# A change to a kernel

A Trainium2 kernel in Tile for eight cores. Each change is traced through the code before it is run; then its result is given, and at the end why.

## The inputs

From the reference program:

~~~python
D_MODEL = 2048
BATCH = 1
SEQ = 256
DEPTH = 1
HEAD_DIM = 64
N_Q_HEADS = 16
N_KV_HEADS = 4
Q_PER_KV = N_Q_HEADS // N_KV_HEADS
ATTN_WIDTH = N_Q_HEADS * HEAD_DIM
KV_WIDTH = N_KV_HEADS * HEAD_DIM
WINDOW = 128
BLOCK = 128
NUM_BUCKETS = 32
MAX_EXACT = NUM_BUCKETS // 2
MAX_DISTANCE = 128
CONV_CHANNELS = D_MODEL // 2
CONV_WIDTH = 31
D_FF = ((8 * D_MODEL + 3 * 256 - 1) // (3 * 256)) * 256
EPS = 1e-6
IN_SIZES = [ATTN_WIDTH, KV_WIDTH, KV_WIDTH, CONV_CHANNELS, CONV_CHANNELS, D_MODEL, D_MODEL]
IN_WIDTH = sum(IN_SIZES)
IN_SPLITS = [int(s) for s in np.cumsum(IN_SIZES)[:-1]]
N_MOD = 6
kernel_name = "hybrid_swa_sink_conformer_conv_gated_block"
_drawn_inputs = setup_float32
def setup_float32(seed: int = 0) -> dict:
    key = jax.random.key(0)
    ks = jax.random.split(key, 24)
    nrm = lambda k, shape, s: jax.random.normal(k, shape, jnp.float32) * s
    d = D_MODEL
    return {
        "x": nrm(ks[0], (BATCH, SEQ, d), 1.0),
        "c": nrm(ks[1], (BATCH, d), 1.0),
        "w_ada": nrm(ks[2], (DEPTH, d, N_MOD * d), 0.5 * d ** -0.5),
        "b_ada": nrm(ks[3], (DEPTH, N_MOD * d), 0.02),
        "norm_mix_g": 1.0 + nrm(ks[4], (DEPTH, d), 0.02),
        "w_in": nrm(ks[5], (DEPTH, d, IN_WIDTH), d ** -0.5),
        "q_norm_g": 1.0 + nrm(ks[6], (DEPTH, HEAD_DIM), 0.02),
        "k_norm_g": 1.0 + nrm(ks[7], (DEPTH, HEAD_DIM), 0.02),
        "attn_sinks": nrm(ks[8], (DEPTH, N_Q_HEADS), 0.5),
        "rel_bias": nrm(ks[9], (NUM_BUCKETS, N_Q_HEADS), 0.5),
        "w_attn_out": nrm(ks[10], (DEPTH, ATTN_WIDTH, d), ATTN_WIDTH ** -0.5),
        "conv_w": nrm(ks[11], (DEPTH, CONV_WIDTH, CONV_CHANNELS), CONV_WIDTH ** -0.5),
        "conv_b": nrm(ks[12], (DEPTH, CONV_CHANNELS), 0.02),
        "conv_ln_g": 1.0 + nrm(ks[13], (DEPTH, CONV_CHANNELS), 0.02),
        "conv_ln_b": nrm(ks[14], (DEPTH, CONV_CHANNELS), 0.02),
        "w_conv_out": nrm(ks[15], (DEPTH, CONV_CHANNELS, d), CONV_CHANNELS ** -0.5),
        "w_mix_out": nrm(ks[16], (DEPTH, d, d), d ** -0.5),
        "norm_ffn_g": 1.0 + nrm(ks[17], (DEPTH, d), 0.02),
        "w_ffn_in": nrm(ks[18], (DEPTH, d, 2 * D_FF), d ** -0.5),
        "w_ffn_out": nrm(ks[19], (DEPTH, D_FF, d), D_FF ** -0.5),
    }
def setup_float32(seed=0):
    import zlib
    import numpy as np
    out = dict(_drawn_inputs(seed))
    spreads = {}
    factors = {'b_ada': 2.994,
     'norm_mix_g': 8.0,
     'q_norm_g': 8.0,
     'k_norm_g': 8.0,
     'attn_sinks': 139.947,
     'rel_bias': 3.959,
     'conv_b': 8.0,
     'conv_ln_g': 29.52,
     'conv_ln_b': 30.882,
     'norm_ffn_g': 8.0}
    for name, (base, spread) in spreads.items():
        noise = np.random.default_rng([zlib.crc32(name.encode()), seed]).standard_normal(out[name].shape)
        drawn = base * np.exp(spread * noise) if base else spread * noise
        out[name] = __import__('jax').numpy.asarray(drawn.astype(out[name].dtype))
    for name, factor in factors.items():
        out[name] = (out[name] * factor).astype(out[name].dtype)
    return out
def setup_inputs():
    return {k: jnp.asarray(v).astype(jnp.bfloat16) for k, v in setup_float32(0).items()}
~~~

## The kernel

This version passes the check below. Parts that the changes do not touch are left out, as marked.

~~~python
import math
import numpy as np
import ml_dtypes
import concourse.bass as bass
import concourse.tile as tile
from concourse import mybir
F32 = mybir.dt.float32
BF = mybir.dt.bfloat16
ACT = mybir.ActivationFunctionType
ALU = mybir.AluOpType
AX = mybir.AxisListType
D = 2048
NCORE = 8
FF = 5632
FS = FF // NCORE
EPS = 1e-6
ALL8 = ("core_a", "core_b", "hbm")
NEG = -1e30
def input_shard_spec():
    last2 = (None, ALL8)
    return {
        "norm_mix_g": last2,
        "norm_ffn_g": last2,
        "attn_sinks": last2,
        "rel_bias": last2,
        "conv_w": (None, None, ALL8),
        "conv_b": last2,
        "conv_ln_g": last2,
        "conv_ln_b": last2,
# ... lines 30 to 52 left out
def kernel(tc, ins, outs):
    nc = tc.nc
    out = outs[0]
    pe, dve, act, pool, sp = nc.tensor, nc.vector, nc.scalar, nc.gpsimd, nc.sync
    groups = [list(range(NCORE))]
    cbf = _constants()
    cbf_d = nc.inline_tensor(cbf, name="cbf")
    fscr = nc.dram_tensor("fscr", [2, 384], BF)
    with (
        tc.sbuf_pool(name="wp", bufs=1) as wp,
        tc.sbuf_pool(name="ap", bufs=1) as ap,
        tc.sbuf_pool(name="tp", bufs=2) as tp,
        tc.psum_pool(name="pp", bufs=6) as pp,
        tc.psum_pool(name="ps", bufs=2) as ps,
    ):
        pid = sp.partition_id()
        inflight = []
        def stream(dst, src):
            ins_ = sp.dma_start(out=dst, in_=src)
            if len(inflight) >= 4:
                tc.add_manual_dep(
                    ins_.ins, inflight[-4].ins.name,
                    mybir.DependencyInfo(mybir.DependencyClass.Sync, mybir.DependencyReason.DATA),
                    reason="stream depth",
                )
            inflight.append(ins_)
        def kview(src, rows0, rows):
            return src[rows0:rows0 + rows, :].rearrange("(k p) c -> p k c", p=128)
        ada_off = {1: 0, 0: 8192, 2: 61440, 4: 69632, 3: 77824, 5: 69632}
# ... lines 82 to 101 stand in the diff
            act.activation(ja[:], xf[:, t, 0:1024], ACT.Square, accum_out=st[:, t, 0:1])
# ... lines 103 to 120 stand in the diff
        ada_src = ins["w_ada"][0]
        def load_ada(s):
            for k4 in range(4):
                stream(wada[s][:, 4 * k4:4 * k4 + 4, :],
                       kview(ada_src[:, bass.ds(pid * 256 + s * D, 256)], 512 * k4, 512))
        wcab = wp.tile([128, 16, 256], BF, name="wcab", offset=16384)
        wqkv = wp.tile([128, 16, 256], BF, name="wqkv", offset=24576)
        diag = wp.tile([128, 31, 128], BF, name="diag", offset=32768)
        wg = [wp.tile([128, 16, 256], BF, name=f"wg{i}", offset=45056 + 8192 * i) for i in range(2)]
        wco = wp.tile([128, 8, 256], BF, name="wco", offset=86016)
        wao = wp.tile([128, 8, 256], BF, name="wao", offset=90112)
# ... lines 132 to 137 stand in the diff
                stream(wcab[:, 4 * k4:4 * k4 + 4, 128 * j:128 * j + 128],
                       kview(win[:, bass.ds(pid * 128 + c0, 128)], 512 * k4, 512))
        sp.dma_start(out=xs[:], in_=ins["x"][0][:, bass.ds(pid * 256, 256)].rearrange("(t p) c -> p t c", p=128))
        for k4 in range(4):
            stream(wqkv[:, 4 * k4:4 * k4 + 4, 0:128], kview(win[:, bass.ds(pid * 128, 128)], 512 * k4, 512))
            if k4 % 2 == 1:
                for j, c0 in enumerate((1024, 1280)):
                    stream(wqkv[:, 4 * k4 - 4:4 * k4 + 4, 128 + 64 * j:192 + 64 * j],
                           kview(win[:, bass.ds((pid // 2) * 64 + c0, 64)], 512 * k4 - 512, 1024))
        for i, c0 in enumerate((3584, 5632)):
            for k4 in range(4):
                stream(wg[i][:, 4 * k4:4 * k4 + 4, :], kview(win[:, bass.ds(pid * 256 + c0, 256)], 512 * k4, 512))
        def stream_mid():
            for s in (2, 4, 3):
                wada[s] = wp.tile([128, 16, 256], BF, name=f"wada{s}", offset=ada_off[s])
            for w, nm in ((wco, "w_conv_out"), (wao, "w_attn_out")):
                for k4 in range(2):
                    stream(w[:, 4 * k4:4 * k4 + 4, :], kview(ins[nm][0], 512 * k4, 512))
            load_ada(2)
            for k4 in range(4):
                stream(wmix[:, 4 * k4:4 * k4 + 4, :], kview(ins["w_mix_out"][0], 512 * k4, 512))
            load_ada(4)
            load_ada(3)
        def stream_ffn():
            wfi_t = wp.tile([128, 16, 2, 704], BF, name="wfi", offset=0)
            wfi = ins["w_ffn_in"][0]
            for c0, cn in ((0, 384), (384, 320)):
                for k2 in range(8):
                    for i in range(2):
                        stream(wfi_t[:, 2 * k2:2 * k2 + 2, i, c0:c0 + cn],
                               kview(wfi[:, bass.ds(pid * FS + (i * FF + c0), cn)], 256 * k2, 256))
            return wfi_t
        def stream_ffn_out():
            wada[5] = wp.tile([128, 16, 256], BF, name="wada5", offset=ada_off[5])
            load_ada(5)
            wfo = wp.tile([128, 6, 8, 256], BF, name="wfo", offset=45056)
            wfo_src = ins["w_ffn_out"][0].rearrange("(r f) c -> f r c", r=8)
            for j in range(5):
                for r4 in range(2):
                    stream(wfo[:, j, 4 * r4:4 * r4 + 4, :], wfo_src[128 * j:128 * j + 128, 4 * r4:4 * r4 + 4, :])
            for e in range(2):
                stream(wfo[64 * e:64 * e + 64, 5, :, :], wfo_src[640:704, :, :])
            return wfo
        ab = ap.tile([128, 4], F32, name="ab")
        aball = ap.tile([128, 8, 4], F32, name="aball")
        h16 = ap.tile([128, 16, 256], BF, name="h16")
        srow = ap.tile([1, 512], F32, name="srow")
        sall = ap.tile([8, 512], F32, name="sall")
        usend = ap.tile([128, 256], BF, name="usend")
        uall = ap.tile([128, 8, 256], BF, name="uall")
        asend = ap.tile([128, 256], BF, name="asend")
        aall = ap.tile([128, 8, 256], BF, name="aall")
        msend = [ap.tile([128, 256], BF, name=f"msend{h}") for h in range(2)]
# ... lines 191 to 198 stand in the diff
        gall += [uall[:], aall[:], mall[0][:], mall[1][:]]
        osend = [ap.tile([128, 256], BF, name=f"osend{t}") for t in range(2)]
        xflat = x1all[:].rearrange("p r k f -> p (r k f)")
        oall = [xflat[:, 2048 * t:2048 * t + 2048].rearrange("p (r f) -> p r f", r=8) for t in range(2)]
        identb = cb[:, 0:128]
        antib = cb[:, 128:256]
# ... lines 205 to 212 stand in the diff
        dve.memset(cmean[:, 0:1], 1.0 / 1024)
        dve.memset(cmean[:, 1:2], 1.0 / 2048)
        upad = ap.tile([128, 286], BF, name="upad")
        pool.memset(upad[:], 0.0)
        dve.memset(rb[32:33, :], 1.0)
        rinvb = ap.tile([128, 257], F32, name="rinvb")
        dve.memset(rinvb[:], 1.0)
# ... lines 220 to 227 stand in the diff
                nsem[0] += 1
# ... lines 229 to 255 stand in the diff
                    for k in range(16):
                        pe.matmul(pm[:, hf:hf + 1], wada[s][:, k, 128 * hf:128 * hf + 128], cact[:, k:k + 1],
                                  start=(k == 0), stop=(k == 15))
                return pm
            mods = ap.tile([128, 6, 2], F32, name="mods")
            def add_bias(s, pm):
# ... lines 262 to 279 stand in the diff
            for k in range(16):
                sc_, sh_ = aball[:, k // 2, k % 2:k % 2 + 1], aball[:, k // 2, 2 + k % 2:3 + k % 2]
                if k % 3 == 2:
                    act.activation(h16[:, k, :], xnT[:, k, :], ACT.Identity, bias=sh_, scale=sc_)
                else:
# ... lines 285 to 324 stand in the diff
            dve.tensor_copy(brow[:], pb[:])
            pool.dma_start(out=fscr[:, :], in_=brow[:])
            bias = ap.tile([128, 2, 256], BF, name="bias")
            for h in range(2):
                v = fscr[h:h + 1, 0:1]
                toe = bass.AP(tensor=v.tensor, offset=v.offset, ap=[[1, 128], [1, 256]])
                pool.dma_start(out=bias[:, h, :], in_=toe)
            xTp = ps.tile([128, 2, 256], BF, name="xTp", tag="sm")
            for kk in range(2):
                for t in range(2):
                    pe.transpose(xTp[:, kk, 128 * t:128 * t + 128], xs[:, t, 128 * kk:128 * kk + 128], identb)
            xT = ap.tile([128, 2, 256], F32, name="xT")
            act.copy(xT[:], xTp[:])
            tg = ap.tile([128, 2, 512], F32, name="tg")
            pg = [pp.tile([128, 512], F32, name=f"pg{i}", tag="acc") for i in range(2)]
            def gate(i, k0, k1):
                for kk, k in [(q // 16, q % 16) for q in range(2 * k0, 2 * k1)]:
                    pe.matmul(pg[i][:, 256 * kk:256 * kk + 256], wg[i][:, k, 128 * kk:128 * kk + 128], hT(k),
                              start=(k == 0), stop=(k == 15))
                if k1 == 16:
                    act.activation(tg[:, i, :], pg[i][:], ACT.Tanh, scale=0.5)
            vb = ap.tile([128, 2, 64], BF, name="vb")
            ssq = ap.tile([128, 2, 3], F32, name="ssq")
            for t in range(2):
# ... lines 349 to 358 stand in the diff
            dve.tensor_copy(snf[:], snk[:])
            nsnf = ap.tile([128, 2], F32, name="nsnf")
            dve.tensor_scalar(nsnf[:], snk[:], -1.0, None, op0=ALU.mult)
            qk = []
            for t in range(2):
                q_ = tp.tile([128, 256], F32, name="qk")
                dve.tensor_tensor(q_[:, 0:128].rearrange("p (h d) -> p h d", d=64), pq[t][:, 0:128].rearrange("p (h d) -> p h d", d=64),
                                  rq[:, t, 0:2].rearrange("p (h o) -> p h o", o=1).to_broadcast([128, 2, 64]), op=ALU.mult)
# ... lines 367 to 383 stand in the diff
                s_ = [pp.tile([128, 256], F32, name=f"sc{b}{h}", tag="acc") for h in range(2)]
                for h in range(2):
                    pe.matmul(s_[h][:, 0:nk], qT[64 * h:64 * h + 64, 128 * b:128 * b + 128], kT[64 * h:64 * h + 64, 0:nk],
                              start=True, stop=False)
# ... lines 388 to 394 stand in the diff
                u2 = slice(2 * b, 2 * b + 2)
                for h in range(2):
# ... lines 397 to 402 stand in the diff
                for h in range(2):
                    pr[b, h] = tp.tile([128, 256], F32, name="pr", bufs=4)
                    act.activation(pr[b, h][:, 0:nk], sc[b][h][:, 0:nk], ACT.Exp, bias=mx[:, 1, 2 * b + h:2 * b + h + 1],
                                   accum_out=mx[:, 3, 2 * b + h:2 * b + h + 1])
                if b == 0:
                    act.activation(mx[:, 4, :], mx[:, 2, :], ACT.Exp)
            prb = {}
            for b in range(2):
                nk = 128 * (b + 1)
                u2 = slice(2 * b, 2 * b + 2)
                dve.tensor_tensor(mx[:, 3, u2], mx[:, 3, u2], mx[:, 4, u2], op=ALU.add)
                dve.reciprocal(mx[:, 0, u2], mx[:, 3, u2])
# ... lines 415 to 432 stand in the diff
                for h in range(2):
                    for i in range(b + 1):
# ... lines 435 to 444 stand in the diff
                for i in range(b + 1):
                    for h in range(2):
                        pe.matmul(pa[64 * h:64 * h + 64, 128 * b:128 * b + 128], vb[:, i, :], prT[b][:, h, 128 * i:128 * i + 128],
# ... lines 448 to 517 stand in the diff
                n_ = tp.tile([128, 258], F32, name="fn", bufs=4)
                dve.tensor_tensor(n_[:, 0:257], p_[:], rinvb[:], op=ALU.mult)
                return n_
            def tok2(t_, p0, n):
                return t_[p0:p0 + n, :].rearrange("p (h t) -> p h t", t=129)[:, :, 0:128]
            def activate(j, gn, un, n, u0):
                sg = tp.tile([128, 258], F32, name="sg")
                act.activation(sg[0:n, 0:257], gn[0:n, 0:257], ACT.Silu, bias=gn[0:n, 128:129])
                for o0 in ((0,) if n == 128 else (0, 64)):
                    dve.scalar_tensor_tensor(gsend[j][o0:o0 + n, :].rearrange("p (h t) -> p h t", t=128), tok2(un, u0, n),
                                             un[u0:u0 + n, 128:129], tok2(sg, 0, n), op0=ALU.add, op1=ALU.mult)
                gather(gall[j], gsend[j][:], "R p f -> S p R f")
            def ffn_group(js):
                acc = {}
                for j in js:
                    for i in range(2 if j < 5 else 1):
                        acc[j, i] = pp.tile([128, 257], F32, name="pf", tag="acc")
                def mm(j, i, k):
                    rhs = x1all[:, k // 2, k % 2, :]
                    if j < 5:
                        pe.matmul(acc[j, i][:], wfi_t[:, k, i, 128 * j:128 * j + 128], rhs, start=(k == 0), stop=(k == 15))
                    else:
                        for q in range(2):
                            pe.matmul(acc[j, 0][64 * q:64 * q + 64, :], wfi_t[:, k, q, 640:704], rhs, start=(k == 0), stop=(k == 15))
# ... lines 542 to 547 stand in the diff
                            mm(j, i, k)
                    if j < 5:
                        gn = scaled(acc[j, 0])
                        un = scaled(acc[j, 1])
                        activate(j, gn, un, 128, 0)
                    else:
                        gn = scaled(acc[j, 0])
                        activate(j, gn, gn, 64, 64)
            ffn_group((0, 1, 2))
            ffn_group((3, 4, 5))
            add_bias(5, modulation(5, "pm5"))
            gdg = ap.tile([128, 2, 128], F32, name="gdg")
            for kk in range(2):
                dve.tensor_scalar(gdg[:, kk, :], identf, mods[:, 5, kk:kk + 1], None, op0=ALU.mult)
            pgt = ps.tile([128, 256], F32, name="pgt", tag="sm")
            pe.matmul(pgt[:], onesf[:], gdg[:].rearrange("p a b -> p (a b)"), start=True, stop=True)
            gtb = ap.tile([128, 256], F32, name="gtb")
            act.copy(gtb[:], pgt[:])
            x1n = ap.tile([128, 2, 256], F32, name="x1n")
            for t in range(2):
                px = ps.tile([128, 256], F32, name="px", tag="sm")
                for kk in range(2):
# ... lines 570 to 592 stand in the diff
~~~

## The check

Each version is built for the chip and then run in the instruction-level simulator with its race detector on. The run must end, and the outputs must be finite and agree with the reference within bounds. A version can fail by a data race, a semaphore race, a deadlock, NaN or inf, wrong values, a read of memory that it has not written, or a refusal by the build. The simulator fills memory that was never written with NaN and refuses most reads of bytes that still belong to an earlier tile. Tile gives a tile its slot at its first write; tiles of one tag take their slots in the order in which the code first writes them, while other ready work may be reordered; a deadlock over slots is found when the kernel is built. The race detector takes semaphore waits and drains, with what follows from them, as order. Queue order serves between TensorE's matmuls and transposes, except in the row-tile case below; on another engine it does not order a compute instruction's write after an earlier compute instruction's read, whatever the distance. It also counts as data races, when nothing orders them, two engines on one PSUM bank and 32-partition quadrant, reads included; two matmuls from different row tiles of one tiling mode into one bank and quadrant; and two Pool instructions in which different Q7 cores both read or both write the same 16 partitions, the cores being counted from each operand's start partition. A wait on an engine's compute instruction covers its earlier compute instructions. Most reads of SBUF or PSUM bytes last written under another tensor's name are refused, padding included.

## Change 1, to the kernel above

~~~diff
--- before.py
+++ after.py
@@ -82,20 +82,22 @@
         xf = wp.tile([128, 2, 2048], BF, name="xf", offset=77824)
         xnT = wp.tile([128, 16, 256], BF, name="xnT", offset=61440)
         xsrc = ins["x"][0].rearrange("(t p) c -> t p c", p=128)
-        for t in range(2):
-            for q in range(2):
-                sp.dma_start(out=xf[:, t, 1024 * q:1024 * q + 1024], in_=xsrc[t, :, 1024 * q:1024 * q + 1024])
-        P1 = ap.tile([32, 128], BF, name="P1")
-        P2 = ap.tile([36, 128], BF, name="P2")
+        sp.dma_start(out=xf[:, 0, 0:1024], in_=xsrc[0, :, 0:1024])
+        sp.dma_start(out=xf[:, 0, 1024:2048], in_=xsrc[0, :, 1024:2048])
+        sp.dma_start(out=xf[:, 1, :], in_=xsrc[1])
+        onesf = ap.tile([128, 128], F32, name="onesf")
+        dve.memset(onesf[:], 1.0)
+        warm = ap.tile([128, 1], F32, name="warm")
+        act.activation(warm[:], onesf[:, 0:1], ACT.Square)
+        P1 = ap.tile([20, 128], BF, name="P1")
+        PB = ap.tile([12, 128], BF, name="PB")
+        P2 = ap.tile([34, 128], BF, name="P2")
+        P3 = ap.tile([2, 128], BF, name="P3")
         act.dma_start(out=P1[0:16, :], in_=ins["c"].rearrange("o (k p) -> (o k) p", p=128))
         cb = ap.tile([128, 640], BF, name="cb")
         act.dma_start(out=cb[:, 0:128], in_=cbf_d[:, 0:128])
-        act.dma_start(out=P1[28:30, :], in_=ins["norm_mix_g"].rearrange("o (k p) -> (o k) p", p=128))
-        act.dma_start(out=P1[30:32, :], in_=ins["norm_ffn_g"].rearrange("o (k p) -> (o k) p", p=128))
-        sp.dma_start(
-            out=P1[16:28, :],
-            in_=ins["b_ada"].rearrange("o (s d) -> (o s) d", s=6)[:, bass.ds(pid * 256, 256)].rearrange("s (h p) -> s h p", p=128),
-        )
+        act.dma_start(out=P1[16:18, :], in_=ins["norm_mix_g"].rearrange("o (k p) -> (o k) p", p=128))
+        act.dma_start(out=P1[18:20, :], in_=ins["norm_ffn_g"].rearrange("o (k p) -> (o k) p", p=128))
         st = ap.tile([128, 2, 2], F32, name="st")
         for t in range(2):
             ja = tp.tile([128, 1024], BF, name="junk")
@@ -103,18 +105,19 @@
             jd = tp.tile([128, 1024], BF, name="junk")
             dve.scalar_tensor_tensor(jd[:], xf[:, t, 1024:2048], 1.0, xf[:, t, 1024:2048], op0=ALU.mult, op1=ALU.mult,
                                      accum_out=st[:, t, 1:2])
-        act.dma_start(out=P2[0:31, :], in_=ins["conv_w"][0])
-        act.dma_start(out=P2[31:32, :], in_=ins["conv_b"][:, :])
-        act.dma_start(out=P2[32:33, :], in_=ins["conv_ln_g"][:, :])
-        act.dma_start(out=P2[33:34, :], in_=ins["conv_ln_b"][:, :])
-        for h in range(2):
-            act.dma_start(out=P2[34:35, 64 * h:64 * h + 64], in_=ins["q_norm_g"][:, :])
-            act.dma_start(out=P2[35:36, 64 * h:64 * h + 64], in_=ins["k_norm_g"][:, :])
+        pool.dma_start(out=P2[0:31, :], in_=ins["conv_w"][0])
+        pool.dma_start(out=P2[31:32, :], in_=ins["conv_b"][:, :])
+        pool.dma_start(out=P2[32:33, :], in_=ins["conv_ln_g"][:, :])
+        pool.dma_start(out=P2[33:34, :], in_=ins["conv_ln_b"][:, :])
         rb = ap.tile([33, 2], BF, name="rb")
-        act.dma_start(out=rb[0:32, :], in_=ins["rel_bias"][:, :], allow_slow_non_contiguous=True)
         snk = ap.tile([128, 2], BF, name="snk")
-        act.dma_start(out=snk[:], in_=ins["attn_sinks"][0:1, :].to_broadcast([128, 2]))
-        act.dma_start(out=cb[:, 128:640], in_=cbf_d[:, 128:640])
+        def late_params():
+            for h in range(2):
+                act.dma_start(out=P3[0:1, 64 * h:64 * h + 64], in_=ins["q_norm_g"][:, :])
+                act.dma_start(out=P3[1:2, 64 * h:64 * h + 64], in_=ins["k_norm_g"][:, :])
+            act.dma_start(out=cb[:, 128:640], in_=cbf_d[:, 128:640])
+            act.dma_start(out=rb[0:32, :], in_=ins["rel_bias"][:, :], allow_slow_non_contiguous=True)
+            act.dma_start(out=snk[:], in_=ins["attn_sinks"][0:1, :].to_broadcast([128, 2]))
         cf = ap.tile([128, 128], F32, name="cf")
         xs = ap.tile([128, 2, 256], BF, name="xs")
         wada = {s: wp.tile([128, 16, 256], BF, name=f"wada{s}", offset=ada_off[s]) for s in (1, 0)}
@@ -132,6 +135,10 @@
         wmix = wp.tile([128, 16, 256], BF, name="wmix", offset=94208)
         win = ins["w_in"][0]
         load_ada(1)
+        sp.dma_start(
+            out=PB[:],
+            in_=ins["b_ada"].rearrange("o (s d) -> (o s) d", s=6)[:, bass.ds(pid * 256, 256)].rearrange("s (h p) -> s h p", p=128),
+        )
         load_ada(0)
         for k4 in range(4):
             for j, c0 in enumerate((1536, 2560)):
@@ -191,8 +198,9 @@
         mall = [ap.tile([128, 8, 256], BF, name=f"mall{h}") for h in range(2)]
         x1send = ap.tile([128, 2, 257], BF, name="x1send")
         x1all = ap.tile([128, 8, 2, 257], BF, name="x1all")
-        r1row = [ap.tile([1, 128], F32, name=f"r1row{h}") for h in range(2)]
-        r1all = [ap.tile([8, 128], F32, name=f"r1all{h}") for h in range(2)]
+        r1row = ap.tile([1, 256], F32, name="r1row")
+        r1all = ap.tile([8, 256], F32, name="r1all")
+        sqx = ap.tile([128, 2, 256], F32, name="sqx")
         gsend = [ap.tile([128, 256], BF, name=f"gsend{j}") for j in range(6)]
         hflat = h16[:].rearrange("p r f -> p (r f)")
         gall = [hflat[:, 2048 * i:2048 * i + 2048].rearrange("p (r f) -> p r f", r=8) for i in range(2)]
@@ -205,8 +213,6 @@
         hotb = cb[0:33, 256:640]
         identf = cf[:, :]
         dve.tensor_copy(cf[:], identb)
-        onesf = ap.tile([128, 128], F32, name="onesf")
-        dve.memset(onesf[:], 1.0)
         mhalf = ap.tile([128, 8], F32, name="mhalf")
         pool.memset(mhalf[:], -0.5)
         cmean = ap.tile([8, 2], F32, name="cmean")
@@ -220,8 +226,8 @@
         def rsqrt_pool(dst, src, n, nm):
             pool.tensor_tensor(dst, src, mhalf[:, 0:n], op=ALU.pow)
         shared = [aball[:], h16[:], sall[:], uall[:], aall[:], mall[0][:], mall[1][:], x1all[:],
-                  r1all[0][:], r1all[1][:]]
-        with tc.collective(replica_groups=groups, shared_outs=shared, sems=18) as cc:
+                  r1all[:]]
+        with tc.collective(replica_groups=groups, shared_outs=shared, sems=17) as cc:
             nsem = [0]
             def gather(o, i, pat):
                 s = cc.sems[nsem[0]]
@@ -229,27 +235,46 @@
                 inc = cc.remote_dma_broadcast_einops(o, i, remote_sem=s, repeat=pat)
                 cc.wait_inc(s, inc, acquire=[o])
             ms = ap.tile([128, 2], F32, name="ms")
-            dve.tensor_tensor(ms[:], st[:, :, 0], st[:, :, 1], op=ALU.add)
-            dve.tensor_scalar(ms[:], ms[:], 1.0 / D, EPS, op0=ALU.mult, op1=ALU.add)
             rin = ap.tile([128, 2], F32, name="rin")
-            rsqrt_pool(rin[:], ms[:], 2, "rin")
             for t in range(2):
-                dve.tensor_scalar(xf[:, t, :], xf[:, t, :], rin[:, t:t + 1], None, op0=ALU.mult)
-            ptp = ps.tile([128, 32], BF, name="ptp", tag="sm")
-            pe.transpose(ptp[:], P1[:], identb[0:32, 0:32])
+                dve.tensor_tensor(ms[:, t:t + 1], st[:, t, 0:1], st[:, t, 1:2], op=ALU.add)
+                dve.tensor_scalar(ms[:, t:t + 1], ms[:, t:t + 1], 1.0 / D, EPS, op0=ALU.mult, op1=ALU.add)
+                rsqrt_pool(rin[:, t:t + 1], ms[:, t:t + 1], 1, "rin")
+                for q in range(2):
+                    hs = slice(1024 * q, 1024 * q + 1024)
+                    dve.tensor_scalar(xf[:, t, hs], xf[:, t, hs], rin[:, t:t + 1], None, op0=ALU.mult)
+            ptp = ps.tile([128, 20], BF, name="ptp", tag="sm")
+            pe.transpose(ptp[:], P1[:], identb[0:20, 0:20])
             PT = ap.tile([128, 68], F32, name="PT")
-            dve.tensor_copy(PT[:, 0:32], ptp[:])
+            dve.tensor_copy(PT[:, 0:16], ptp[:, 0:16])
+            dve.tensor_copy(PT[:, 28:32], ptp[:, 16:20])
             th = ap.tile([128, 16], F32, name="th")
             act.activation(th[:], PT[:, 0:16], ACT.Tanh, scale=0.5)
             dve.scalar_tensor_tensor(th[:], th[:], 1.0, PT[:, 0:16], op0=ALU.add, op1=ALU.mult)
             cact = ap.tile([128, 16], BF, name="cact")
             dve.tensor_scalar(cact[:], th[:], 0.5, None, op0=ALU.mult)
+            late_params()
             for t in range(2):
                 for q in range(2):
                     tq = pp.tile([128, 8, 128], BF, name="tq", tag="acc")
                     for k in range(8):
                         pe.transpose(tq[:, k, :], xf[:, t, 128 * (8 * q + k):128 * (8 * q + k) + 128], identb)
                     (dve.tensor_copy if q == 0 else act.copy)(xnT[:, 8 * q:8 * q + 8, 128 * t:128 * t + 128], tq[:])
+            ptp2 = ps.tile([128, 34], BF, name="ptpb", tag="sm")
+            pe.transpose(ptp2[:], P2[:], identb[0:34, 0:34])
+            dve.tensor_copy(PT[:, 32:66], ptp2[:])
+            convw = ap.tile([128, 31], F32, name="convw")
+            dve.tensor_scalar(convw[:], PT[:, 32:63], 0.5, None, op0=ALU.mult)
+            lnh = ap.tile([128, 2], F32, name="lnh")
+            dve.tensor_scalar(lnh[:], PT[:, 64:66], 0.5, None, op0=ALU.mult)
+            def taps(eng, j0, j1):
+                for j in range(j0, j1):
+                    if eng is act:
+                        act.activation(diag[:, j, :], identb, ACT.Copy, scale=convw[:, j:j + 1])
+                    else:
+                        eng.tensor_scalar(diag[:, j, :], identb, convw[:, j:j + 1], None, op0=ALU.mult)
+            taps(act, 12, 19)
+            taps(dve, 0, 6)
             def modulation(s, nm):
                 pm = ps.tile([128, 2], F32, name=nm, tag="sm")
                 for hf in range(2):
@@ -262,18 +287,22 @@
                 dve.tensor_tensor(mods[:, s, :], pm[:], PT[:, 16 + 2 * s:18 + 2 * s], op=ALU.add)
             def scale_of(dst, s, g0):
                 dve.scalar_tensor_tensor(dst, mods[:, s, :], 1.0, PT[:, g0:g0 + 2], op0=ALU.add, op1=ALU.mult)
-            add_bias(1, modulation(1, "pm1"))
+            pm1 = modulation(1, "pm1")
+            ptb = ps.tile([128, 12], BF, name="ptb", tag="sm")
+            pe.transpose(ptb[:], PB[:], identb[0:12, 0:12])
+            dve.tensor_copy(PT[:, 16:28], ptb[:])
+            add_bias(1, pm1)
             scale_of(ab[:, 0:2], 1, 28)
             pm0 = modulation(0, "pm0")
             dve.tensor_tensor(ab[:, 2:4], pm0[:], PT[:, 16:18], op=ALU.add)
             gather(aball[:], ab[:], "R p f -> S p R f")
-            ptp2 = ps.tile([128, 36], BF, name="ptpb", tag="sm")
-            pe.transpose(ptp2[:], P2[:], identb[0:36, 0:36])
-            dve.tensor_copy(PT[:, 32:68], ptp2[:])
-            convw = ap.tile([128, 31], F32, name="convw")
-            dve.tensor_scalar(convw[:], PT[:, 32:63], 0.5, None, op0=ALU.mult)
-            lnh = ap.tile([128, 2], F32, name="lnh")
-            dve.tensor_scalar(lnh[:], PT[:, 64:66], 0.5, None, op0=ALU.mult)
+            taps(pool, 19, 31)
+            pwarm = pp.tile([128, 512], F32, name="pwarm", tag="acc")
+            for i in range(6):
+                pe.matmul(pwarm[:], upad[:, 0:128], xnT[:, 0:2, :].rearrange("p k t -> p (k t)"), start=True, stop=True)
+            ptq = ps.tile([128, 2], BF, name="ptq", tag="sm")
+            pe.transpose(ptq[:], P3[:], identb[0:2, 0:2])
+            dve.tensor_copy(PT[:, 66:68], ptq[:])
             qg = ap.tile([128, 1], F32, name="qg")
             dve.tensor_scalar(qg[:], PT[:, 66:67], 0.125, None, op0=ALU.mult)
             kg = PT[:, 67:68]
@@ -285,40 +314,33 @@
                     dve.tensor_scalar(h16[:, k, :], xnT[:, k, :], sc_, sh_, op0=ALU.mult, op1=ALU.add)
             def hT(k):
                 return h16[:, k, :]
-            dsplit = [0] * 15 + [1] * 8 + [2] * 8
-            for j in range(31):
-                if dsplit[j] == 0:
-                    dve.tensor_scalar(diag[:, j, :], identb, convw[:, j:j + 1], None, op0=ALU.mult)
-                elif dsplit[j] == 1:
-                    act.activation(diag[:, j, :], identb, ACT.Copy, scale=convw[:, j:j + 1])
-                else:
-                    pool.tensor_scalar(diag[:, j, :], identb, convw[:, j:j + 1], None, op0=ALU.mult)
+            taps(dve, 6, 12)
             stream_mid()
             pc = [pp.tile([128, 256], F32, name=f"pc{j}", tag="acc") for j in range(2)]
             for k in range(16):
                 for j in range(2):
                     pe.matmul(pc[j][:], wcab[:, k, 128 * j:128 * j + 128], hT(k), start=(k == 0), stop=(k == 15))
-            pq = [pp.tile([128, 256], F32, name=f"pq{t}", tag="acc") for t in range(2)]
-            def qkv(k0, k1):
-                for k in range(k0, k1):
-                    for t in range(2):
-                        pe.matmul(pq[t][:], hT(k)[:, 128 * t:128 * t + 128], wqkv[:, k, :], start=(k == 0), stop=(k == 15))
             tb = tp.tile([128, 256], F32, name="tb")
             act.activation(tb[:], pc[1][:], ACT.Tanh, scale=0.5)
             dve.scalar_tensor_tensor(upad[:, 30:286], tb[:], 1.0, pc[0][:], op0=ALU.add, op1=ALU.mult)
-            qkv(0, 8)
             pv = pp.tile([128, 256], F32, name="pv", tag="acc")
+            pq = [pp.tile([128, 256], F32, name=f"pq{t}", tag="acc") for t in range(2)]
+            def qkv(t, k0, k1):
+                for k in range(k0, k1):
+                    pe.matmul(pq[t][:], hT(k)[:, 128 * t:128 * t + 128], wqkv[:, k, :], start=(k == 0), stop=(k == 15))
+            qkv(0, 0, 8)
             for j in range(31):
                 pe.matmul(pv[:], diag[:, j, :], upad[:, j:j + 256], start=(j == 0), stop=(j == 30))
             vs = ap.tile([128, 512], F32, name="vs")
             cbias = PT[:, 63:64]
             act.activation(vs[:, 0:256], pv[:], ACT.Identity, bias=cbias)
             act.activation(vs[:, 256:512], pv[:], ACT.Square, bias=cbias)
-            qkv(8, 16)
+            qkv(0, 8, 16)
             pst = ps.tile([1, 512], F32, name="pst", tag="sm")
             pe.matmul(pst[:], onesf[:, 0:1], vs[:], start=True, stop=True)
             dve.tensor_copy(srow[:], pst[:])
             gather(sall[:], srow[:], "R p f -> S (R p) f")
+            qkv(1, 0, 16)
             pb = ps.tile([2, 384], F32, name="pb", tag="sm")
             pe.matmul(pb[:], rb[:], hotb, start=True, stop=True)
             brow = ap.tile([2, 384], BF, name="brow")
@@ -349,10 +371,10 @@
                 sq = tp.tile([128, 192], F32, name="sq")
                 act.activation(sq[:], pq[t][:, 0:192], ACT.Square)
                 dve.tensor_reduce(ssq[:, t, :], sq[:].rearrange("p (g d) -> p g d", d=64), axis=AX.X, op=ALU.add)
-            ssf = ssq[:].rearrange("p t g -> p (t g)")
-            dve.tensor_scalar(ssf, ssf, 1.0 / 64, EPS, op0=ALU.mult, op1=ALU.add)
             rq = ap.tile([128, 2, 3], F32, name="rq")
-            rsqrt_pool(rq[:].rearrange("p t g -> p (t g)"), ssf, 6, "rq")
+            for t in range(2):
+                dve.tensor_scalar(ssq[:, t, :], ssq[:, t, :], 1.0 / 64, EPS, op0=ALU.mult, op1=ALU.add)
+                rsqrt_pool(rq[:, t, :], ssq[:, t, :], 3, "rq")
             for t in range(2):
                 act.copy(vb[:, t, :], pq[t][:, 192:256])
             snf = ap.tile([128, 2], F32, name="snf")
@@ -367,17 +389,31 @@
                 for h in range(2):
                     dve.tensor_scalar(q_[:, 128 + 64 * h:192 + 64 * h], pq[t][:, 128:192], rq[:, t, 2:3], None, op0=ALU.mult)
                 qk.append(q_)
-            gate(0, 0, 16)
+            gate(0, 0, 8)
             qkT = []
             for i, gn_ in ((1, kg), (0, qg[:])):
                 pt = ps.tile([128, 256], F32, name="pqk", tag="sm")
                 for t in range(2):
                     pe.transpose(pt[:, 128 * t:128 * t + 128], qk[t][:, 128 * (i):128 * i + 128], identf)
                 d_ = ap.tile([128, 256], F32, name=f"qkT{i}")
-                dve.tensor_scalar(d_[:], pt[:], gn_, None, op0=ALU.mult)
+                if i == 1:
+                    act.activation(d_[:], pt[:], ACT.Copy, scale=gn_)
+                else:
+                    dve.tensor_scalar(d_[:], pt[:], gn_, None, op0=ALU.mult)
                 qkT.append(d_)
             kT, qT = qkT
-            gate(1, 0, 4)
+            pcol = pp.tile([128, 4], F32, name="pcol", tag="acc")
+            for i in range(4):
+                pe.matmul(pcol[:, i:i + 1], sall[:, 128 * i:128 * i + 128], cmean[:, 0:1], start=True, stop=True)
+            lcol = ap.tile([128, 4], F32, name="lcol")
+            dve.tensor_copy(lcol[:], pcol[:])
+            lv = ap.tile([128, 4], F32, name="lv")
+            dve.tensor_tensor(lv[:, 0:2], lcol[:, 0:2], lcol[:, 0:2], op=ALU.mult)
+            dve.tensor_tensor(lv[:, 0:2], lcol[:, 2:4], lv[:, 0:2], op=ALU.subtract)
+            dve.tensor_scalar(lv[:, 0:2], lv[:, 0:2], 0.0, EPS, op0=ALU.max, op1=ALU.add)
+            lr = ap.tile([128, 4], F32, name="lr")
+            rsqrt_pool(lr[:, 0:2], lv[:, 0:2], 2, "lr")
+            gate(0, 8, 12)
             sc = []
             for b in range(2):
                 nk = 128 * (b + 1)
@@ -388,7 +424,7 @@
                 for h in range(2):
                     pe.matmul(s_[h][:, 0:nk], antib, bias[:, h, 256 - nk:256], start=False, stop=True)
                 sc.append(s_)
-            gate(1, 4, 8)
+            gate(0, 12, 16)
             mx = ap.tile([128, 5, 4], F32, name="mx")
             for b in range(2):
                 nk = 128 * (b + 1)
@@ -397,6 +433,13 @@
                     dve.tensor_reduce(mx[:, 0, 2 * b + h:2 * b + h + 1], sc[b][h][:, 0:nk], axis=AX.X, op=ALU.max)
                 dve.scalar_tensor_tensor(mx[:, 1, u2], mx[:, 0, u2], -1.0, nsnf[:], op0=ALU.mult, op1=ALU.min)
                 dve.tensor_tensor(mx[:, 2, u2], mx[:, 1, u2], snf[:], op=ALU.add)
+            dve.scalar_tensor_tensor(lr[:, 2:4], lcol[:, 0:2], -1.0, lr[:, 0:2], op0=ALU.mult, op1=ALU.mult)
+            ldg = ap.tile([128, 4, 128], F32, name="ldg")
+            for i in range(4):
+                dve.tensor_scalar(ldg[:, i, :], identf, lr[:, i:i + 1], None, op0=ALU.mult)
+            pln = ps.tile([128, 512], F32, name="pln", tag="sm")
+            pe.matmul(pln[:], onesf[:], ldg[:].rearrange("p a b -> p (a b)"), start=True, stop=True)
+            gate(1, 0, 4)
             pr = {}
             for b in range(2):
                 nk = 128 * (b + 1)
@@ -415,18 +458,15 @@
                 for h in range(2):
                     prb[b, h] = tp.tile([128, 256], BF, name="prb", bufs=4)
                     dve.tensor_scalar(prb[b, h][:, 0:nk], pr[b, h][:, 0:nk], mx[:, 0, 2 * b + h:2 * b + h + 1], None, op0=ALU.mult)
-            pcol = ps.tile([128, 4], F32, name="pcol", tag="sm")
-            for i in range(4):
-                pe.matmul(pcol[:, i:i + 1], sall[:, 128 * i:128 * i + 128], cmean[:, 0:1], start=True, stop=True)
-            lcol = ap.tile([128, 4], F32, name="lcol")
-            dve.tensor_copy(lcol[:], pcol[:])
-            lv = ap.tile([128, 4], F32, name="lv")
-            dve.tensor_tensor(lv[:, 0:2], lcol[:, 0:2], lcol[:, 0:2], op=ALU.mult)
-            dve.tensor_tensor(lv[:, 0:2], lcol[:, 2:4], lv[:, 0:2], op=ALU.subtract)
-            dve.tensor_scalar(lv[:, 0:2], lv[:, 0:2], 0.0, EPS, op0=ALU.max, op1=ALU.add)
-            lr = ap.tile([128, 4], F32, name="lr")
-            rsqrt_pool(lr[:, 0:2], lv[:, 0:2], 2, "lr")
-            gate(1, 8, 12)
+            z = ap.tile([128, 256], F32, name="z")
+            dve.scalar_tensor_tensor(z[:], vs[:, 0:256], lnh[:, 0:1], pln[:, 0:256], op0=ALU.mult, op1=ALU.mult)
+            dve.scalar_tensor_tensor(z[:], pln[:, 256:512], lnh[:, 0:1], z[:], op0=ALU.mult, op1=ALU.add)
+            tz = ap.tile([128, 256], F32, name="tz")
+            act.activation(tz[:], z[:], ACT.Tanh, bias=lnh[:, 1:2])
+            dve.tensor_scalar(z[:], z[:], lnh[:, 1:2], None, op0=ALU.add)
+            dve.scalar_tensor_tensor(usend[:], tz[:], 1.0, z[:], op0=ALU.add, op1=ALU.mult)
+            gather(uall[:], usend[:], "R p f -> S p R f")
+            gate(1, 4, 12)
             prT = {}
             for b in range(2):
                 ptp2 = ps.tile([128, 2, 256], BF, name="ptp2", tag="sm")
@@ -435,10 +475,6 @@
                         pe.transpose(ptp2[:, h, 128 * i:128 * i + 128], prb[b, h][:, 128 * i:128 * i + 128], identb)
                 prT[b] = tp.tile([128, 2, 256], BF, name="prT")
                 dve.tensor_copy(prT[b][:, :, 0:128 * (b + 1)], ptp2[:, :, 0:128 * (b + 1)])
-            dve.scalar_tensor_tensor(lr[:, 2:4], lcol[:, 0:2], -1.0, lr[:, 0:2], op0=ALU.mult, op1=ALU.mult)
-            ldg = ap.tile([128, 4, 128], F32, name="ldg")
-            for i in range(4):
-                dve.tensor_scalar(ldg[:, i, :], identf, lr[:, i:i + 1], None, op0=ALU.mult)
             gate(1, 12, 16)
             pa = pp.tile([128, 256], F32, name="pa", tag="acc")
             for b in range(2):
@@ -448,70 +484,73 @@
                                   start=(i == 0), stop=(i == b))
             act.copy(asend[:], pa[:])
             gather(aall[:], asend[:], "R p f -> S p R f")
-            pln = ps.tile([128, 512], F32, name="pln", tag="sm")
-            pe.matmul(pln[:], onesf[:], ldg[:].rearrange("p a b -> p (a b)"), start=True, stop=True)
-            z = ap.tile([128, 256], F32, name="z")
-            dve.tensor_tensor(z[:], vs[:, 0:256], pln[:, 0:256], op=ALU.mult)
-            dve.tensor_tensor(z[:], z[:], pln[:, 256:512], op=ALU.add)
-            dve.tensor_scalar(z[:], z[:], lnh[:, 0:1], lnh[:, 1:2], op0=ALU.mult, op1=ALU.add)
-            tz = ap.tile([128, 256], F32, name="tz")
-            act.activation(tz[:], z[:], ACT.Tanh)
-            dve.scalar_tensor_tensor(usend[:], tz[:], 1.0, z[:], op0=ALU.add, op1=ALU.mult)
-            gather(uall[:], usend[:], "R p f -> S p R f")
+            pyc = pp.tile([128, 2, 256], F32, name="pyc", tag="acc")
+            for kk in range(2):
+                for r in range(8):
+                    pe.matmul(pyc[:, kk, :], wco[:, r, 128 * kk:128 * kk + 128], uall[:, r, :], start=(r == 0), stop=(r == 7))
+            mc = ap.tile([128, 2, 256], F32, name="mc")
+            dve.scalar_tensor_tensor(mc[:], tg[:, 1, :].rearrange("p (k t) -> p k t", t=256), 1.0, pyc[:], op0=ALU.add, op1=ALU.mult)
             add_bias(2, modulation(2, "pm2"))
             gt2 = ap.tile([128, 2], F32, name="gt2")
             dve.tensor_scalar(gt2[:], mods[:, 2, :], 0.5, None, op0=ALU.mult)
-            for hf in range(2):
-                tok = slice(128 * hf, 128 * hf + 128)
-                for kk in range(2):
-                    fs = slice(128 * kk, 128 * kk + 128)
-                    py = pp.tile([128, 256], F32, name="py", tag="acc")
-                    for i, (w, src) in enumerate(((wao, aall), (wco, uall))):
-                        for r in range(8):
-                            pe.matmul(py[:, 128 * i:128 * i + 128], w[:, r, fs], src[:, r, tok], start=(r == 0), stop=(r == 7))
-                    mt = tp.tile([128, 256], F32, name="mt")
-                    for i in range(2):
-                        dve.scalar_tensor_tensor(mt[:, 128 * i:128 * i + 128], tg[:, i, 256 * kk + 128 * hf:256 * kk + 128 * hf + 128],
-                                                 1.0, py[:, 128 * i:128 * i + 128], op0=ALU.add, op1=ALU.mult)
-                    dve.tensor_tensor(msend[hf][:, fs], mt[:, 0:128], mt[:, 128:256], op=ALU.add)
-                gather(mall[hf][:], msend[hf][:], "R p f -> S p R f")
             add_bias(4, modulation(4, "pm4"))
             Af = ap.tile([128, 2], F32, name="Af")
             scale_of(Af[:], 4, 30)
+            gA = ap.tile([128, 2], F32, name="gA")
+            dve.tensor_tensor(gA[:], gt2[:], Af[:], op=ALU.mult)
+            xTA = ap.tile([128, 2, 256], F32, name="xTA")
+            for kk in range(2):
+                act.activation(xTA[:, kk, :], xT[:, kk, :], ACT.Copy, scale=Af[:, kk:kk + 1])
+            tga = tg[:, 0, :].rearrange("p (k t) -> p k t", t=256)
+            for hf in range(2):
+                tok = slice(128 * hf, 128 * hf + 128)
+                py = pp.tile([128, 2, 128], F32, name="py", tag="acc")
+                for kk in range(2):
+                    for r in range(8):
+                        pe.matmul(py[:, kk, :], wao[:, r, 128 * kk:128 * kk + 128], aall[:, r, tok], start=(r == 0), stop=(r == 7))
+                mt = tp.tile([128, 2, 128], F32, name="mt")
+                dve.scalar_tensor_tensor(mt[:], tga[:, :, tok], 1.0, py[:], op0=ALU.add, op1=ALU.mult)
+                dve.tensor_tensor(msend[hf][:].rearrange("p (k t) -> p k t", t=128), mt[:], mc[:, :, tok], op=ALU.add)
+                gather(mall[hf][:], msend[hf][:], "R p f -> S p R f")
             add_bias(3, modulation(3, "pm3"))
             dve.tensor_copy(x1send[:, :, 128:129], mods[:, 3, :].rearrange("p (k o) -> p k o", o=1))
             x1 = ap.tile([128, 2, 256], F32, name="x1")
             for hf in range(2):
                 tok = slice(128 * hf, 128 * hf + 128)
                 so = 0 if hf == 0 else 129
-                pr1 = ps.tile([1, 128], F32, name="pr1", tag="sm")
+                pm = []
                 for kk in range(2):
-                    fs = slice(128 * kk, 128 * kk + 128)
-                    pm = pp.tile([128, 128], F32, name="pmix", tag="acc")
+                    p_ = pp.tile([128, 128], F32, name="pmix", tag="acc")
                     for k in range(16):
-                        pe.matmul(pm[:], wmix[:, k, fs], mall[hf][:, k // 2, 128 * (k % 2):128 * (k % 2) + 128],
+                        pe.matmul(p_[:], wmix[:, k, 128 * kk:128 * kk + 128], mall[hf][:, k // 2, 128 * (k % 2):128 * (k % 2) + 128],
                                   start=(k == 0), stop=(k == 15))
-                    dve.scalar_tensor_tensor(x1[:, kk, tok], pm[:], gt2[:, kk:kk + 1], xT[:, kk, tok], op0=ALU.mult, op1=ALU.add)
-                    act.activation(x1send[:, kk, so:so + 128], x1[:, kk, tok], ACT.Copy, scale=Af[:, kk:kk + 1])
+                    dve.scalar_tensor_tensor(x1send[:, kk, so:so + 128], p_[:], gA[:, kk:kk + 1], xTA[:, kk, tok], op0=ALU.mult, op1=ALU.add)
+                    pm.append(p_)
                 lo, hi = (0, 129) if hf == 0 else (129, 257)
                 gather(x1all[:, :, :, lo:hi], x1send[:, :, lo:hi], "R p k f -> S p R k f")
                 for kk in range(2):
-                    sqx = tp.tile([128, 128], F32, name="sqx")
-                    act.activation(sqx[:], x1[:, kk, tok], ACT.Square)
-                    pe.matmul(pr1[:], onesf[:, 0:1], sqx[:], start=(kk == 0), stop=(kk == 1))
-                dve.tensor_copy(r1row[hf][:], pr1[:])
-                gather(r1all[hf][:], r1row[hf][:], "R p f -> S (R p) f")
-            r1c = ap.tile([128, 4], F32, name="r1c")
-            for hf in range(2):
-                prc = ps.tile([128, 1], F32, name="prc", tag="sm")
-                pe.matmul(prc[:], r1all[hf][:], cmean[:, 1:2], start=True, stop=True)
-                dve.tensor_scalar(r1c[:, hf:hf + 1], prc[:], EPS, None, op0=ALU.add)
-                rsqrt_pool(r1c[:, 2 + hf:3 + hf], r1c[:, hf:hf + 1], 1, "r1c")
-                rdg = tp.tile([128, 128], F32, name="rdg")
-                dve.tensor_scalar(rdg[:], identf, r1c[:, 2 + hf:3 + hf], None, op0=ALU.mult)
-                prb_ = ps.tile([128, 128], F32, name="prb_", tag="sm")
-                pe.matmul(prb_[:], onesf[:], rdg[:], start=True, stop=True)
-                dve.tensor_copy(rinvb[:, 129 * hf:129 * hf + 128], prb_[:])
+                    dve.scalar_tensor_tensor(x1[:, kk, tok], pm[kk][:], gt2[:, kk:kk + 1], xT[:, kk, tok], op0=ALU.mult, op1=ALU.add)
+                    act.activation(sqx[:, kk, tok], x1[:, kk, tok], ACT.Square)
+            def second_norm():
+                pr1 = ps.tile([1, 256], F32, name="pr1", tag="sm")
+                for kk in range(2):
+                    pe.matmul(pr1[:], onesf[:, 0:1], sqx[:, kk, :], start=(kk == 0), stop=(kk == 1))
+                dve.tensor_copy(r1row[:], pr1[:])
+                gather(r1all[:], r1row[:], "R p f -> S (R p) f")
+            def second_norm_scale():
+                prc = ps.tile([128, 2], F32, name="prc", tag="sm")
+                for hf in range(2):
+                    pe.matmul(prc[:, hf:hf + 1], r1all[:, 128 * hf:128 * hf + 128], cmean[:, 1:2], start=True, stop=True)
+                r1c = ap.tile([128, 4], F32, name="r1c")
+                dve.tensor_scalar(r1c[:, 0:2], prc[:], EPS, None, op0=ALU.add)
+                rsqrt_pool(r1c[:, 2:4], r1c[:, 0:2], 2, "r1c")
+                rdg = ap.tile([128, 2, 128], F32, name="rdg")
+                for hf in range(2):
+                    dve.tensor_scalar(rdg[:, hf, :], identf, r1c[:, 2 + hf:3 + hf], None, op0=ALU.mult)
+                prb_ = ps.tile([128, 256], F32, name="prb_", tag="sm")
+                pe.matmul(prb_[:], onesf[:], rdg[:].rearrange("p a b -> p (a b)"), start=True, stop=True)
+                for hf in range(2):
+                    dve.tensor_copy(rinvb[:, 129 * hf:129 * hf + 128], prb_[:, 128 * hf:128 * hf + 128])
             wfi_t = stream_ffn()
             wfo = stream_ffn_out()
             def scaled(p_):
@@ -542,6 +581,10 @@
                 for k in range(12):
                     for j, i in acc:
                         mm(j, i, k)
+                    if js[0] == 0 and k == 1:
+                        second_norm()
+                    if js[0] == 0 and k == 7:
+                        second_norm_scale()
                 for j in js:
                     for i in range(2 if j < 5 else 1):
                         for k in range(12, 16):
@@ -570,23 +613,24 @@
                     pe.transpose(px[:, 128 * kk:128 * kk + 128], x1[:, kk, 128 * t:128 * t + 128], identf)
                 act.copy(x1n[:, t, :], px[:])
             po = [pp.tile([128, 256], F32, name=f"po{t}", tag="acc") for t in range(2)]
-            def full(j, r):
-                for t in range(2):
-                    pe.matmul(po[t][:], gall[j][:, r, 128 * t:128 * t + 128], wfo[:, j, r, :],
-                              start=(j == 0 and r == 0), stop=False)
-            for j in range(5):
-                for r in range(8):
-                    full(j, r)
+            def out_mm(t, j0, j1):
+                for j in range(j0, j1):
+                    for r in range(8):
+                        pe.matmul(po[t][:], gall[j][:, r, 128 * t:128 * t + 128], wfo[:, j, r, :],
+                                  start=(j == 0 and r == 0), stop=(t == 1 and j == 4 and r == 7))
+            out_mm(0, 0, 5)
+            out_mm(1, 0, 2)
             for r in range(8):
                 for t in range(2):
                     pe.matmul(po[t][:], gall[5][64 * t:64 * t + 64, r, 128 * t:128 * t + 128],
-                              wfo[64 * t:64 * t + 64, 5, r, :], start=False, stop=(r == 7))
+                              wfo[64 * t:64 * t + 64, 5, r, :], start=False, stop=(t == 0 and r == 7))
             def fin(t):
                 fe = tp.tile([128, 256], F32, name="fe")
                 dve.tensor_tensor(fe[:], po[t][:], gtb[:], op=ALU.mult)
                 dve.tensor_tensor(osend[t][:], fe[:], x1n[:, t, :], op=ALU.add)
                 gather(oall[t], osend[t][:], "R p f -> S p R f")
             fin(0)
+            out_mm(1, 2, 5)
             fin(1)
         for t in range(2):
             sp.dma_start(out=out[0, 128 * t:128 * t + 128, :], in_=oall[t].rearrange("p r f -> p (r f)"))
~~~

### Trace

1. Hunks in diff order.
 - Loads: xf in three DMAs. onesf moves up. `warm`, PB and P3 are new, with P1 at 20 rows and P2 at 34. conv rows move to the Pool queue, and q/k gains, cb[:,128:640], rb and snk move into `late_params()`. b_ada goes to PB after `load_ada(1)`.
 - Norm buffers: r1row/r1all become one pair, `sqx` goes from tp to ap, and sems drop from 18 to 17.
 - Start: ms/rin per t, PT filled in pieces, `taps` over diag, `ptb`, `pwarm`, `ptq`.
 - Middle: qkv per t, rq per t, kT scaled on ACT, pcol moves from tag "sm" to "acc", layer norm and the uall gather come earlier, gate order is swapped.
 - Mix: pyc/mc, gA/xTA, py as [128,2,128], x1send straight from PSUM.
 - FFN: `second_norm` and `second_norm_scale` run inside group 0, and rdg moves to ap. Output: `out_mm` split by t.

2. Are the PT columns all written before they are read? `PT[:, 0:16]` and `PT[:, 28:32]` come from ptp, 16:28 from ptb, 32:66 from ptp2, 66:68 from ptq. ptb's copy stands before `add_bias(1, pm1)`, and ptq's before qg and kg. The row map holds: conv_b row 31 is column 63, ln rows 32 and 33 are columns 64 and 65, q/k are 66 and 67. Closed.

3. diag: `taps(act, 12, 19)`, `taps(dve, 0, 6)`, `taps(pool, 19, 31)` and `taps(dve, 6, 12)` cover 0..30 once each, before `pe.matmul(pv[:], diag[:, j, :], ...)`. The Pool operands are all in SBUF and start at partition 0.

4. Does pwarm read unwritten bytes? upad is fully zeroed by `pool.memset(upad[:], 0.0)`, and xnT[:,0:2,:] is written by the four tq copies. The output is 512 fp32, one bank, and nothing reads it. xnT's bytes go to wada2 only in `stream_mid()`, later in the code. No fault.

5. Semaphores: aball 1, sall 1, uall 1, aall 1, mall 2, x1all 2, r1all 1, gall 6, oall 2 make 17, which matches `sems=17`.

6. Can "acc" (6 slots) deadlock? First writes run tq×4, pwarm, pc0, pc1, pq0, pv, pq1, pg0, pcol, sc×4, pg1. At the last sc tile the live set is at most pg0, pcol and four sc tiles, six, and the readers of pq and pv stand earlier. In group 0 six pf tiles fill the pool, while pr1, prc and prb_ use "sm". No cycle appears.

7. "sm" (2 slots): pm1 and ptb are live together; pm0 needs one of their slots, and ptb's is freed first, by its copy. Closed.

8. `second_norm_scale()` at k=7 makes TensorE wait for r1all from every core. Each core sends at k=1, ahead of that wait, so there is no mutual wait.

9. Values: z becomes vs·lnh0·r + lnh0·shift, tanh gets bias lnh1, and lnh1 is then added to z; this equals the old chain. x1send = pmix·gt2·Af + xT·Af equals Af·x1. mc uses tg[:,1] with wco and tga uses tg[:,0] with wao, as before. Each new two-tensor VectorE operation has one PSUM input.

10. Output: po[0] stops at the row-tiled r=7, po[1] at j=4, r=7. The two 64-row tiles write different banks. Does `fin(0)` overwrite x1all on a core still reading it? po[0] needs gall[5] from all cores, and each core sends gsend[5] after its last x1all matmul. Closed.

11. Does SBUF still hold everything? ap gains sqx 2048, mc 2048, xTA 2048, rdg 1024, PB 256, P3 256 and small tiles, while tp loses two pairs of 512. The total must be formed.
 - wp: the highest end is wmix, 94208 + 8192 = 102400.
 - tp: junk 4096, tb 2048, sq 1536, qk 2048, pr 4096, prb 2048, prT 2048, mt 2048, fn 4×1056 = 4224, sg 2112, fe 2048: 28352.

12. ap, padded to 32 bytes.
 - onesf 512, warm 32, P1/PB/P2/P3 1024, cb 1280, st/rb/snk 96, cf 512, xs 1024, ab 32, aball 128: 4640.
 - h16 8192, srow and sall 4096, usend/uall/asend/aall 9216, msend 1024, mall 8192: running 35360.
 - x1send 1056, x1all 8224, r1row and r1all 2048, sqx 2048, gsend 3072, osend 1024: 52832.
 - mhalf and cmean 64, upad 576, rinvb 1056, ms through qg 704: 55232.
 - vs 2048, brow 768, bias 1024, xT 2048, tg 4096: 65216. vb, ssq, rq, snf, nsnf 384, qkT 2048, lcol/lv/lr/mx 192, ldg 2048, z and tz 2048: 71936.
 - mc 2048, gt2/Af/gA 96, xTA 2048, x1 2048, r1c 32, rdg 1024, gdg 1024, gtb 1024, x1n 2048: 83328.

13. Sum: 102400 + 83328 + 28352 = 214080 bytes per partition. The Trainium skill's SBUF page gives 224 KiB active less 16 KiB for the descriptor scratch, about 208 KiB usable: 212992. The excess is 1088 bytes.

14. Is the excess an artefact of the count? Small tiles on few partitions (srow, P3) still reserve their bytes on all partitions. Dropping all padding saves about 720 bytes, leaving roughly 213360, still above. The old version by the same count: ap 75584, tp 30400, wp 102400, total 208384, which fits with 4608 to spare, consistent with its passing. Growth is 5696, more than the spare. Left-out lines could only add tiles. Without `offset=`, different tags do not share slots, so early deaths such as xT's give nothing back.

15. Weighing: ordering, slots, semaphores and values close on printed lines. The space total does not close; it would be met at the build, on every schedule. The remaining doubt is the builder's exact limit, given as approximately 208 KiB. The forecast is a refusal by the build for lack of SBUF space.

Verdict before the run: the build refuses it (chance of passing: 30 in 100).

### Result

The version was refused by the build.

~~~text
ValueError: Not enough space for pool "tp" with 27.6875 kb per partition, max_allocated=0 in MemoryType.SB. There was 26.46875 kb per partition left
Pool allocated at kernel.py:77
~~~

## Trying a fix

Steps 13 to 15 found this. Pool "tp" asks for 27.6875 kb, step 11's 28352 bytes, and 26.46875 kb remain, 27104. The shortfall is 1248 bytes, 160 above step 13's 1088. Single-use `tb` owns two 1024-byte slots; sharing those of `fe` frees 2048.

~~~diff
--- before.py
+++ after.py
@@ -321,5 +321,5 @@
                 for j in range(2):
                     pe.matmul(pc[j][:], wcab[:, k, 128 * j:128 * j + 128], hT(k), start=(k == 0), stop=(k == 15))
-            tb = tp.tile([128, 256], F32, name="tb")
+            tb = tp.tile([128, 256], F32, name="tb", tag="tf")
             act.activation(tb[:], pc[1][:], ACT.Tanh, scale=0.5)
             dve.scalar_tensor_tensor(upad[:, 30:286], tb[:], 1.0, pc[0][:], op0=ALU.add, op1=ALU.mult)
@@ -626,5 +626,5 @@
                               wfo[64 * t:64 * t + 64, 5, r, :], start=False, stop=(t == 0 and r == 7))
             def fin(t):
-                fe = tp.tile([128, 256], F32, name="fe")
+                fe = tp.tile([128, 256], F32, name="fe", tag="tf")
                 dve.tensor_tensor(fe[:], po[t][:], gtb[:], op=ALU.mult)
                 dve.tensor_tensor(osend[t][:], fe[:], x1n[:, t, :], op=ALU.add)
~~~

Pool "tp" falls to 26304 bytes against 27104 left, so 800 stay spare. `tb` is last read when `upad` is filled, long before either `fe` is written, and each tile is written whole before its read, so the shared slots add no cycle. The remaining risk is a fault that the refusal hid, such as a race in the reordered gathers or the split output; steps 2 to 10 close those on printed lines. Chance of passing: 82 in 100.

The patched version passed the check.

The run confirms the space cure under the check: the patched version builds and passes, though it was not run on a chip. By count, 800 bytes stay spare. The patch cures the fault by sharing slots between `tb` and `fe`. It gives up no part of the change. A write of `fe` may have to wait for the last read of `tb`, but that read stands far earlier in the code and does not depend on `fe`. No single hunk of the change is proven alone.

## Why change 1 failed

All SBUF pools that are open together must fit in one partition. In a pool such as "tp" each tag counts times its bufs, even where a tag such as "tb" is written only once; "wp", whose tiles are placed by offset, counts up to its highest end. The rule comes from the message and from the size in the Trainium skill's SBUF page. The kernel before the change gave `tb` and `fe` separate pairs of slots too; only spare space protected it, 5696 - 1248 = 4448 bytes.

On a chip. The build refuses this version, so no program exists and nothing reaches a chip.

The trace in hindsight. The forecast was right. Steps 11 to 14 decided it; the wp and tp totals of step 11 recount exactly.

Step 13, "The excess is 1088 bytes": the message gives 1248. The printed ap tiles do add up to 83328; with wp's 102400 and the 27104 left, the message implies a limit of 212832, 160 bytes below 212992. For the same reason step 14's "4608 to spare" is 4448.

Step 14, "saves about 720 bytes": the listed padding recounts to 696.

Step 9, "Each new two-tensor VectorE operation has one PSUM input": `gA` has none; the true bound is at most one.

Step 1, "gate order is swapped": it is not. In both versions all of gate 0 stands before gate 1; only the pieces and the work between them change.

Step 4, "written by the four tq copies": `xnT[:, 0:2, :]` is written by the two copies with q == 0; the other two write k 8 to 15. The bytes are written all the same.

The message settles step 15's doubt as to whether the build refuses; it does not print the limit itself, and 212992 was only an assumption of the count. The trace named no second fault, and the patched version showed none.

To carry over. When a change adds or enlarges SBUF tiles or moves them between pools, add up all SBUF pools that are open together, in bytes per partition, against about 208 KiB: each tag times its bufs, and tiles placed by offset up to their highest end. Allow for tiles in lines that are not printed.
